# A change to a kernel

A Trainium2 kernel in Tile. Each change is traced through the code before it is run; then its result is given, and at the end why.

## The inputs

From the reference program:

~~~python
D_MODEL = 1024
BATCH = 1
SEQ = 256
DEPTH = 2
CHUNK = 64
Q_BLOCK = 128
HEAD_DIM = 64
FOX_HEADS = 8
FOX_DIM = FOX_HEADS * HEAD_DIM
GLA_HEADS = 4
GLA_DK = 64
GLA_DV = 128
GLA_QK = GLA_HEADS * GLA_DK
GLA_V = GLA_HEADS * GLA_DV
GLA_RANK = 16
GLA_TAU = 16.0
MIX_WIDTH = FOX_DIM + GLA_V
IN_COLS = 3 * FOX_DIM + FOX_HEADS + 2 * GLA_QK + 2 * GLA_V + GLA_RANK
S5_GROUP = 16
S5_GROUPS = D_MODEL // S5_GROUP
S5_STATE = 64
D_FF = 2816
N_EXPERTS = 8
TOP_K = 2
EXPERT_FF = 2816
N_EVEN = (DEPTH + 1) // 2
N_ODD = DEPTH // 2
EPS = 1e-6
kernel_name = "fox_gla_s5_moe_adaln_hybrid"
~~~

The reference program's inputs, by name, type and shape:

~~~text
x: float32 [1, 256, 1024]
c: float32 [1, 1024]
e_norm_mix: float32 [1, 1024]
e_mod_mix_w: float32 [1, 1024, 3072]
e_mod_mix_b: float32 [1, 3072]
e_w_in: float32 [1, 1024, 3096]
e_fox_fb: float32 [1, 8]
e_gla_w2: float32 [1, 16, 256]
e_gla_b2: float32 [1, 256]
e_gla_norm: float32 [1, 128]
e_w_o: float32 [1, 1024, 1024]
e_norm_ffn: float32 [1, 1024]
e_mod_ffn_w: float32 [1, 1024, 3072]
e_mod_ffn_b: float32 [1, 3072]
e_ffn_gate: float32 [1, 1024, 2816]
e_ffn_up: float32 [1, 1024, 2816]
e_ffn_down: float32 [1, 2816, 1024]
o_norm_mix: float32 [1, 1024]
o_mod_mix_w: float32 [1, 1024, 3072]
o_mod_mix_b: float32 [1, 3072]
o_w_in: float32 [1, 1024, 1024]
o_lam_re: float32 [1, 64, 64]
o_lam_im: float32 [1, 64, 64]
o_log_dt: float32 [1, 64]
o_b_re: float32 [1, 64, 64, 16]
o_b_im: float32 [1, 64, 64, 16]
o_c_re: float32 [1, 64, 16, 64]
o_c_im: float32 [1, 64, 16, 64]
o_d_skip: float32 [1, 1024]
o_w_glu: float32 [1, 1024, 1024]
o_w_o: float32 [1, 1024, 1024]
o_norm_ffn: float32 [1, 1024]
o_mod_ffn_w: float32 [1, 1024, 3072]
o_mod_ffn_b: float32 [1, 3072]
o_router: float32 [1, 1024, 8]
o_exp_gate: float32 [1, 8, 1024, 2816]
o_exp_up: float32 [1, 8, 1024, 2816]
o_exp_down: float32 [1, 8, 2816, 1024]
final_norm: float32 [1024]
~~~

## The kernel

This version passes the check below. Parts that the changes do not touch are left out, as marked.

~~~python
import math
from contextlib import ExitStack
import numpy as np
import concourse.bass as bass
import concourse.tile as tile
from concourse import mybir
F32 = mybir.dt.float32
F32R = mybir.dt.float32r
I32 = mybir.dt.int32
AF = mybir.ActivationFunctionType
OP = mybir.AluOpType
AX = mybir.AxisListType
D = 1024
S = 256
NCH = D // 128
# ... lines 16 to 27 left out
def make_consts():
# ... lines 29 to 52 left out
    c[:, C_LOW:C_LOW + 64] = np.tril(np.ones((8, 8)), -1).reshape(64)
    return c
START = (0, 2, 2, 2, 2, 0)
MODS = ("mod", "mod half")
# ... lines 57 to 63 left out
def layout(inputs):
    r = {n: np.ascontiguousarray(inputs[n]) for n in _INS}
    col = lambda v: v.reshape(-1, 128).T
    c = make_consts()
    c[:, C_C:C_C + 8] = col(inputs["c"])
    r["consts"] = c
    r["vecs"] = np.concatenate([inputs[m.replace("mod", "norm")].reshape(-1, 128) for m in NORMS]
# ... lines 71 to 78 left out
    s[:, S_B2:S_B2 + 2] = col(inputs["e_gla_b2"])
    s[:, S_GN:S_GN + 128] = inputs["e_gla_norm"].reshape(1, 128)
    r["smalls"] = s
    st = lambda z: z.reshape(32, 2, 64).transpose(1, 2, 0).reshape(128, 32)
# ... lines 83 to 90 left out
    z5 = z[..., 2 * D:2 * D + 512].reshape(NE, NCH, 128, D)
    z2 = z[..., 2 * D + 512:].reshape(NE, 4, 2, 128, 512).transpose(0, 1, 3, 2, 4).reshape(NE, 4, 128, D)
# ... lines 93 to 97 left out
class Stream:
    def __init__(self, b, hl_bufs, width, look):
# ... lines 100 to 102 left out
        self.loaded = self.prepped = self.taken = 0
        self.raw, self.hl = {}, {}
        self.waiting = self.split = 0
# ... lines 106 to 110 left out
    def add(self, key, src, kind="w"):
        self.specs.append((key, src, kind))
    def load(self, n):
        self.fill(n)
    def slot(self, name):
        slot = self.free.pop(0)
        if slot[1] is None:
            return slot[0], slot
        return slot[0].tile([128, self.width], F32, name=name, tag=slot[1], bufs=max(slot[2], 1)), slot
    def lend(self, tile, once=True):
        self.free += [(tile[:, i], None, 0 if once else -1) for i in range(tile.shape[1])]
    def fill(self, limit=1 << 30):
        b = self.b
        while self.loaded < min(limit, len(self.specs)) and self.free:
            i = self.loaded
            key, src, kind = self.specs[i]
            if kind == "raw" and not self.ready:
                return
            self.free = [s for s in self.free if i <= self.until.get(s[1], i)]
            if not self.free:
                return
            t, slot = self.slot(f"raw{i}")
            if kind == "custom":
                t = src(t)
            elif kind == "raw":
                b.nc.sync.dma_start(out=t, in_=src())
                t = t.unsqueeze(1)
            else:
                a, n = src.shape[1], src.shape[2]
                t = t[:, :a * n].rearrange("p (a n) -> p a n", a=a)
                b.nc.sync.dma_start(out=t, in_=src)
            self.raw[i] = (t, slot)
            self.loaded += 1
    def prep_next(self, later=False):
        b, nc = self.b, self.b.nc
        i = self.prepped
# ... lines 147 to 154 stand in the diff
            slots = [x for x in self.hl_slots if i <= self.until.get(x[1], i)]
            pool, tag, bufs = slots[self.split % len(slots)]
            self.split += 1
            hl = pool.tile([128, 2, self.width], F32R, name=f"hl{i}", tag=tag, bufs=bufs)
            hi = hl[:, 0, :a * n].rearrange("p (a n) -> p a n", a=a)
            lo = hl[:, 1, :a * n].rearrange("p (a n) -> p a n", a=a)
            nc.scalar.activation(hi, raw, AF.Copy)
            self.hl[i] = (hi, lo)
            self.waiting += 1
        self.prepped += 1
        def rest():
            if kind not in MODS:
                nc.vector.tensor_tensor(out=lo, in0=raw, in1=hi.bitcast(F32), op=OP.subtract)
            if slot[2]:
                self.free.append(slot)
            self.fill()
        if later:
            return rest
        rest()
    def raw_next(self):
        return self.prepped < len(self.specs) and self.specs[self.prepped][2] == "raw"
    def take_raw(self, key):
        i = self.taken
        assert self.specs[i][0] == key and self.prepped == i, (self.specs[i][0], key)
        self.taken = self.prepped = i + 1
        return self.raw.pop(i)
    def release(self, slots):
        self.free += [s for s in slots if s[2]]
        self.fill()
    def take(self, key, ahead=True):
        while self.specs[self.taken][2] in MODS:
            if self.prepped <= self.taken:
                self.prep_next()
            self.taken += 1
        assert self.specs[self.taken][0] == key, (self.specs[self.taken][0], key)
        while self.prepped < len(self.specs) and not self.raw_next() and (
                self.prepped <= self.taken or ahead and self.waiting < self.look + 1):
            self.prep_next()
        hl = self.hl.pop(self.taken)
        self.taken += 1
        self.waiting -= 1
        return hl
class Trunk:
    def __init__(self, tc, ins, out, dbg=None):
        self.tc, self.nc, self.ins, self.out = tc, tc.nc, ins, out
        self.dbg = dbg or {}
        self.u, self.sched, self.npsum = 0, {}, 0
    def dump(self, name, ap):
        if name in self.dbg:
            self.nc.sync.dma_start(out=self.dbg[name], in_=ap)
    def on(self, u, fn):
        assert u > self.u
        self.sched.setdefault(u, []).append(fn)
    def after(self, n, fn):
        if not n:
            return fn()
        self.on(self.u + n, fn)
    def tick(self):
        self.u += 1
        for fn in self.sched.pop(self.u, []):
            fn()
    def flush(self):
        while self.sched:
            for fn in self.sched.pop(min(self.sched)):
                fn()
    def ps(self, shape=None):
        self.npsum += 1
        return self.psum.tile(shape or [128, 512], F32, name=f"ps{self.npsum}", tag="ps", bufs=self.nps)
    def mm3(self, out, lh, ll, rh, rl, start, stop):
        mm = self.nc.tensor.matmul
# ... lines 225 to 243 stand in the diff
        if (sec, i) == (1, 0):
            self.acc = self.keep.tile([128, D], F32, name=f"acch{h}", tag="acc", bufs=2)
        acc = self.acc[:, 512 * sec:512 * sec + 512]
        for j in range(2):
            k = 2 * i + j
            if k == 0:
                nc.vector.tensor_scalar(out=acc, in0=raw[:, j, :], scalar1=self.csil[:, k:k + 1], scalar2=None,
                                        op0=OP.mult)
            else:
                nc.vector.scalar_tensor_tensor(out=acc, in0=raw[:, j, :], scalar=self.csil[:, k:k + 1], in1=acc,
                                               op0=OP.mult, op1=OP.add)
    def mod_half_end(self, m, h):
        nc = self.nc
        p = self.ps()
        for j in range(32):
            q = 32 * (j % 4)
            nc.tensor.matmul(p[q:q + 32, j // 4:j // 4 + 1], self.acc[:, 32 * j:32 * j + 32], self.ones[:, 0:1],
                             start=True, stop=True)
        ks = slice(4 * h, 4 * h + 4)
        col = self.keep.tile([128, 8], F32, name=f"colh{h}", tag=f"colh{h}", bufs=1)
        nc.vector.tensor_tensor(out=col[:, 4:8], in0=p[:, 4:8], in1=self.normw[m][:, ks], op=OP.mult)
        nc.vector.tensor_tensor(out=col[:, 4:8], in0=col[:, 4:8], in1=self.modb[m, 1][:, ks], op=OP.add)
        nc.vector.tensor_tensor(out=col[:, 0:4], in0=p[:, 0:4], in1=self.modb[m, 0][:, ks], op=OP.add)
# ... lines 267 to 285 stand in the diff
    def gate_diag(self, m):
        nc, col = self.nc, self.cols[m, 2]
        self.gd = []
        for h in range(2):
            d = self.keep.tile([128, 4, 128], F32, name="gdiag", tag="t2k", bufs=4)
            for j in range(4):
                nc.vector.tensor_scalar(out=d[:, j, :], in0=self.ident, scalar1=col[:, 4 * h + j:4 * h + j + 1],
                                        scalar2=None, op0=OP.mult)
            self.gd.append(d)
    def gate_mm(self):
        self.gp = []
        for d in self.gd:
            p = self.ps()
            for j in range(4):
                self.nc.tensor.matmul(p[:, 128 * j:128 * j + 128], self.ones, d[:, j, :], start=True, stop=True)
            self.gp.append(p)
    def gate_out(self, tag="gate"):
        self.gate = self.keep.tile([128, D], F32, name="gate", tag=tag, bufs=1)
        for h in range(2):
            self.nc.scalar.copy(self.gate[:, 512 * h:512 * h + 512], self.gp[h])
    def square(self, tt, h, junk):
        nc = self.nc
        if h == 0:
            self.ss[tt] = self.keep.tile([128, 3], F32, name="ss", tag="ss", bufs=4)
        nc.scalar.activation(junk, self.X[:, tt, 512 * h:512 * h + 512], AF.Square, scale=1.0 / math.sqrt(D),
# ... lines 311 to 318 left out
    def norm_diag(self, tt):
        if tt == 0:
            t = self.keep.tile([128, 2, 128], F32, name="rd", tag="xn", bufs=1)
            self.rd = [t[:, 0], t[:, 1]]
        (self.nc.vector if tt else self.nc.gpsimd).tensor_scalar(out=self.rd[tt], in0=self.ident, scalar1=self.r[tt], scalar2=None, op0=OP.mult)
    def hT_tiles(self):
        hh = self.keep.tile([128, NCH, S], F32R, name="hT_hi", tag="hT_hi", bufs=1)
        hl = self.keep.tile([128, NCH, S], F32R, name="hT_lo", tag="hT_lo", bufs=1)
        return hh, hl
    def norm_T(self, tt, ks=range(NCH)):
        if ks[0] == 0:
            self.pT[tt] = []
        for k in ks:
            if k in (ks[0], 2, 6):
                p = self.ps([128, 4, 128])
# ... lines 334 to 338 left out
    def modulate(self, m):
        nc = self.nc
        hh, hl = self.h = self.hT_tiles()
        def step(tt, c2, act=None):
            ts = slice(128 * tt, 128 * tt + 128)
            h = self.keep.tile([128, 2, 128], F32, name="hf", tag="t2k", bufs=4)
# ... lines 345 to 353 left out
            (nc.scalar.copy if act == 3 else nc.vector.tensor_copy)(hh[:, sl, ts], h)
            nc.vector.tensor_tensor(out=hl[:, sl, ts], in0=h, in1=hh[:, sl, ts].bitcast(F32), op=OP.subtract)
        return step
    def ws_units(self, key, n, hh, hl, bank, units=None, ahead=True):
# ... lines 358 to 378 left out
    def out_proj(self, key, hh, hl, m, step, hold=False, last=2):
        banks = [[self.ps() for _ in range(2)] for _ in range(2)]
        self.after(2, lambda: self.gate_diag(m))
        self.after(4, self.gate_mm)
        self.after(5, self.gate_out)
# ... lines 384 to 394 left out
    def closing(self, parts, banks, step, hold=False):
        nc, st = self.nc, self.st
        while st.specs[st.prepped][2] in MODS:
            st.prep_next()
        lo = (lambda: None) if st.raw_next() else st.prep_next(later=True)
        for n in range(4):
# ... lines 401 to 405 left out
            y = self.keep.tile([128, 512], F32, name="yg", tag="t2k", bufs=4)
# ... lines 407 to 439 left out
    def mixer(self):
        nc, at = self.nc, self.at
        v, a = nc.vector, nc.scalar
        hh, hl = self.h
# ... lines 444 to 446 left out
        on = lambda u, fn: self.on(u0 + u, fn)
        banks = {}
        st = self.st
        for key, i in (("fq", 0), ("fq", 1), ("fk", 0), ("fk", 1), ("gq", 0), ("gk", 0)):
# ... lines 451 to 453 left out
            if key == "gk":
                while st.prepped < 23:
                    st.prep_next()
                self.mod_half_end("e_mod_mix", 1)
            banks[key, i] = self.ps([128, 2, S])
# ... lines 459 to 463 left out
        def ws(key, nb, name, scale):
            t = at.tile([128, 2 * nb, S], F32, name=name, tag=name)
            for i in range(nb):
                bank = banks[key, i]
                self.ws_units((key, i), 2, hh, hl, bank, (1,))
                if scale is None:
                    a.copy(t[:, 2 * i:2 * i + 2, :], bank)
# ... lines 471 to 473 left out
        def ts(key, name, func):
            t = at.tile([128, 2, 512], F32, name=name, tag=name)
            banks = [self.ps() for _ in range(2)]
# ... lines 477 to 524 left out
    def decay_in(self):
        nc = self.nc
        self.pz = self.ps([128, 2, S])
# ... lines 528 to 531 left out
        nc, at = self.nc, self.at
# ... lines 533 to 540 left out
    def gate_act(self, i):
        nc, at = self.nc, self.at
# ... lines 543 to 548 left out
        nc.scalar.activation(x, x, AF.Ln, bias=self.ones[:, 0:1])
    def gate_sum(self):
        nc, at = self.nc, self.at
# ... lines 552 to 558 left out
        nc, at, cs = self.nc, self.at, self.cst
# ... lines 560 to 570 left out
    def level(self, l):
        nc, at, bl = self.nc, self.at, self.bl
# ... lines 573 to 579 left out
        if l <= 64:
            mid = B[:, :, 0, l - 1:l].to_broadcast([128, 256 // l, l])
# ... lines 582 to 586 left out
        else:
# ... lines 588 to 592 left out
            sub(e4[:, :, 0, :], t01.to_broadcast([128, 2, 64]), c4[:, :, 0, :])
            sub(e4[:, :, 1, :], tot[:, :, 1, :].to_broadcast([128, 2, 64]), c4[:, :, 1, :])
            nc.vector.tensor_copy(e4[:, :, 2, :], c4[:, :, 2, :])
            nc.vector.tensor_tensor(out=e4[:, :, 3, :], in0=tot[:, :, 2, :].to_broadcast([128, 2, 64]),
# ... lines 597 to 603 left out
    def gla_scores(self, par, part):
        nc, at = self.nc, self.at
# ... lines 606 to 613 left out
        bk = self.gb[par, part] = self.ps()
# ... lines 615 to 640 left out
    def gla_mask(self, par, part):
        nc, at = self.nc, self.at
        bk = self.gb.pop((par, part))
        AT = self.AT.rearrange("p (b r) t c -> p r b t c", r=2)
        if part == 0:
            AXv = self.AX.rearrange("p (b r) c -> p r b c", r=2)
            nc.scalar.copy(AXv[:, par], bk[:, 0:256].rearrange("p (b c) -> p b c", b=2))
            v2 = bk[:, 256:512].rearrange("p (b t c) -> p b t c", b=2, t=2)
            for b in range(2):
                nc.scalar.copy(AT[0:64, par, b, :, 64:128], v2[0:64, b])
            return
        if part == 1:
            v3 = bk[:, 0:128].rearrange("p (b t c) -> p b t c", b=2, t=2)
            for b in range(2):
                for q in (0, 64):
                    nc.scalar.copy(AT[q:q + 32, par, b, :, q + 32:q + 64], v3[q:q + 32, b])
            self.gdl[par] = at.tile([128, 4, 32, 6], F32, name="dl", tag="dl", bufs=2)
        dl = self.gdl[par]
        for j in range(3 * part - 3, 3 * part):
            c = 128 + 128 * (j % 3)
            nc.vector.tensor_tensor(out=dl[:, :, :, j], in0=bk[:, c:c + 128].rearrange("p (n c) -> p n c", c=32),
                                    in1=self.lvl[:, j, :].unsqueeze(1).to_broadcast([128, 4, 32]), op=OP.mult)
# ... lines 663 to 665 left out
    def gla_place(self, par):
# ... lines 667 to 669 left out
        for i in range(4):
            for b in range(2):
                R = slice(32 * i, 32 * i + 32)
                (nc.scalar.copy if b else nc.vector.tensor_copy)(AT[R, par, b, :, R], dv[R, b])
    def gla_pv(self):
        nc = self.nc
        self.go = [self.ps([128, 4, 128]) for _ in range(2)]
# ... lines 677 to 684 left out
        nc, at = self.nc, self.at
# ... lines 686 to 691 left out
    def gla_ss(self):
# ... lines 693 to 695 left out
        nc.gpsimd.tensor_tensor(out=ss[:, 8:16], in0=ss[:, 0:8], in1=self.mhalf.to_broadcast([128, 8]), op=OP.pow)
    def gla_norm(self):
        nc = self.nc
        sg = self.gg.rearrange("p t (h c) -> p t h c", h=4)
        nc.vector.tensor_tensor(out=sg.rearrange("p t h c -> p (t h) c"), in0=sg.rearrange("p t h c -> p (t h) c"),
                                in1=self.gnorm.unsqueeze(1).to_broadcast([128, 8, 128]), op=OP.mult)
# ... lines 702 to 707 left out
    def gla_T(self):
        nc = self.nc
        self.gt = []
        for h2 in range(2):
            p = self.ps([128, 2, S])
            for j in range(2):
                for t in range(2):
                    nc.tensor.transpose(p[:, j, 128 * t:128 * t + 128], self.sg[:, t, 2 * h2 + j, :], self.ident)
# ... lines 716 to 723 left out
    def fox_begin(self):
        kp, at = self.keep, self.at
# ... lines 726 to 734 left out
    def fox_scores(self, par, which):
        nc = self.nc
        P = slice(64 * par, 64 * par + 64)
        for i in which:
            w, hps = (128, range(4)) if i == 0 else (S, range(2 * i - 2, 2 * i))
            rows = slice(0, 128) if i == 0 else slice(128, 256)
            b = self.ps([128, 512 // w, w])
# ... lines 742 to 745 left out
    def fox_mask(self, par, which):
        nc = self.nc
        ca = self.cst[:, C_CAUS:C_CAUS + 128]
        for i in which:
            b, w = self.fb_banks.pop((par, i)), self.fox_view(par, i)
            if i:
                nc.scalar.copy(w[:, :, 0:128], b[:, :, 0:128])
            d = slice(0, 128) if i == 0 else slice(128, 256)
            n = 4 if i == 0 else 2
            nc.vector.tensor_tensor(out=w[:, :, d], in0=b[:, :, d], in1=ca.unsqueeze(1).to_broadcast([128, n, 128]),
# ... lines 756 to 779 left out
    def fox_T(self, hp):
        nc = self.nc
        for q in range(2):
            h = 2 * hp + q
            pt = self.ps()
            nc.tensor.transpose(pt[:, 0:128], self.P0[:, h, :], self.ident)
            nc.tensor.transpose(pt[:, 128:256], self.P1[:, h, 0:128], self.ident)
            nc.tensor.transpose(pt[:, 256:384], self.P1[:, h, 128:256], self.ident)
            self.PT[h] = pt
    def fox_Tout(self, hp):
        nc = self.nc
        for q in range(2):
            h = 2 * hp + q
            t = self.at.tile([128, 384], F32, name="PT", tag="PT", bufs=4)
            (nc.vector.tensor_copy if q else nc.scalar.copy)(t, self.PT[h][:, :384])
            self.PT[h] = t
    def fox_PV(self, hp):
        nc = self.nc
        o = self.ps()
        for q in range(2):
            h = 2 * hp + q
            R, t = slice(64 * q, 64 * q + 64), self.PT.pop(h)
            nc.tensor.matmul(o[R, 0:256], self.fv[:, 0, 64 * h:64 * h + 64], t[:, 0:256], start=True, stop=False)
            nc.tensor.matmul(o[R, 128:256], self.fv[:, 1, 64 * h:64 * h + 64], t[:, 256:384], start=False, stop=True)
        self.fo[hp] = o
    def fox_out(self, hp):
        self.parts(self.mh[:, hp, :], self.ml[:, hp, :], self.fo.pop(hp)[:, 0:256])
    def ffn(self):
        nc, kp = self.nc, self.keep
        hh, hl = self.h
        down = [[self.ps() for _ in range(2)] for _ in range(2)]
        nb = FF // 256
        hid = {}
        def gate_up(i):
            g = self.ps([128, 2, S])
            self.ws_units(("fg", i), 2, hh, hl, g)
            s = kp.tile([128, 2, S], F32, name="fsil", tag="t2k", bufs=4)
            self.after(G1, lambda: nc.scalar.activation(s, g, AF.Silu))
            u = self.ps([128, 2, S])
            self.ws_units(("fu", i), 2, hh, hl, u)
            h = kp.tile([128, 2, S], F32, name="fh", tag="t2k", bufs=4)
            self.after(G2, lambda: nc.vector.tensor_tensor(out=h, in0=u, in1=s, op=OP.mult))
            hid[i] = h
        def split(i, hi, lo):
# ... lines 824 to 827 left out
            self.after(hi, lambda: nc.scalar.activation(a, h, AF.Copy))
            self.after(lo, lambda: nc.vector.tensor_tensor(out=b, in0=h, in1=a.bitcast(F32), op=OP.subtract))
        def down_u(i):
            a, b = hid.pop(i)
# ... lines 832 to 842 left out
        for i in range(1, nb):
            if i == nb - 1:
                self.after(1, lambda: self.gate_diag("e_mod_ffn"))
                self.after(3, self.gate_mm)
                self.after(4, self.gate_out)
# ... lines 848 to 850 left out
        a, b = hid.pop(nb - 1)
# ... lines 852 to 882 left out
    def s5_tables(self, u0):
        nc, s5, kp, I = self.nc, self.s5, self.keep, self.ins
# ... lines 885 to 887 left out
        on = lambda u, fn: self.on(u0 + u, fn)
# ... lines 889 to 897 left out
        st = {}
# ... lines 899 to 940 left out
        def c_expand():
            for h in range(2):
                P = slice(64 * h, 64 * h + 64)
                a.copy(st["Cx"][P, 0, :, h, :], bc[P, 2])
                a.activation(st["Cx"][P, 1, :, h, :], bc[P, 3], AF.Copy, scale=-1.0)
        B = lambda z, n=16: z.unsqueeze(2).to_broadcast([128, z.shape[1], n])
# ... lines 947 to 969 left out
        def hc_out(q, t):
            sl = slice(8 * q, 8 * q + 8)
            for h in range(2):
                P = slice(64 * h, 64 * h + 64)
                Hv = self.H[P].rearrange("p r i (t h k) -> p r i t h k", t=4, h=2)
                a.copy(Hv[:, sl, 0, t, h, :], st["HC"][P, t % 2, 0])
                a.activation(Hv[:, sl, 1, t, h, :], st["HC"][P, t % 2, 1], AF.Copy, scale=-1.0)
        def expand(u):
            for i in range(2):
                for h in range(2):
                    P = slice(64 * h, 64 * h + 64)
                    (v.tensor_copy if h else a.copy)(
                        st["X"][P, i].rearrange("p r t h k -> p (r t) h k")[:, :, h, :],
                        st["GC"][P, i, 4 * u:4 * u + 4].rearrange("p r t k -> p (r t) k"))
        def g_T(i):
            p = st["gT"] = self.ps([128, 4, 128])
            for r in range(4):
                nc.tensor.transpose(p[:, r, :], st["X"][:, i, r].rearrange("p t h k -> p (t h k)"), self.ident)
        def g_out(q, u, i):
            r0 = 8 * q + 4 * u
            (v.tensor_copy if i else a.copy)(self.G[:, r0:r0 + 4, i, :], st["gT"])
        def lag(q, u):
            p = st["lg"] = self.ps()
            for r in range(4):
                for i in range(2):
                    nc.tensor.matmul(p[32 * r:32 * r + 32, 0:128],
                                     st["Cx"][:, i, 8 * q + 4 * u + r].rearrange("p h k -> p (h k)"),
                                     st["X"][:, i, r].rearrange("p t h k -> p (t h k)"), start=(i == 0),
                                     stop=(i == 1))
        def lag_out():
# ... lines 1000 to 1012 stand in the diff
            tt(R[96:128], R[96:128], d[96:128], OP.add)
            for t, s0, d0, n in ((3, 0, 0, 128), (2, 32, 0, 32), (2, 64, 32, 32), (2, 96, 64, 32), (1, 64, 0, 64),
                                 (0, 96, 0, 32)):
                (v.tensor_copy if n > 32 else a.copy)(self.L[d0:d0 + n, sl, 32 * t:32 * t + 32], R[s0:s0 + n])
        def e_begin():
            E = self.E = s5.tile([128, 2, 32, 64], F32, name="E", tag="E")
            c4 = st["c4"] = s5.tile([128, 4, 32], F32, name="s5c4")
            tt(c4[:, 0], co, co, OP.mult)
            tt(c4[:, 1], si, si, OP.mult)
            tt(c4[:, 0], c4[:, 0], c4[:, 1], OP.subtract)
            v.scalar_tensor_tensor(out=c4[:, 1], in0=co, scalar=2.0, in1=si, op0=OP.mult, op1=OP.mult)
            tt(c4[:, 2], c4[:, 0], c4[:, 0], OP.mult)
            tt(c4[:, 3], c4[:, 1], c4[:, 1], OP.mult)
            tt(c4[:, 2], c4[:, 2], c4[:, 3], OP.subtract)
            v.scalar_tensor_tensor(out=c4[:, 3], in0=c4[:, 0], scalar=2.0, in1=c4[:, 1], op0=OP.mult, op1=OP.mult)
            g.memset(E[:, 0, :, 0:1], 1.0)
            g.memset(E[:, 1, :, 0:1], 0.0)
            g.tensor_copy(E[:, 0, :, 1:2], c4[:, 2].unsqueeze(2))
            g.tensor_copy(E[:, 1, :, 1:2], c4[:, 3].unsqueeze(2))
        def e_double(k):
            E, c4 = self.E, st["c4"]
# ... lines 1034 to 1045 left out
            on(4 + i, fn)
        on(9, lambda: (alloc_G(), gc(0), c_expand()))
        on(10, lambda: alloc_H())
        def alloc_G():
            self.G = s5.tile([128, 32, 2, 128], F32, name="G", tag="G")
        def alloc_H():
            self.H = s5.tile([128, 32, 2, 128], F32, name="H", tag="H")
            for q in range(4):
                g.memset(self.H[:, 8 * q:8 * q + 8], 0.0)
        self.L = s5.tile([128, 32, 128], F32, name="L", tag="L")
        st["Cx"] = s5.tile([128, 2, 32, 2, 16], F32, name="Cx", tag="E")
        st["X"] = s5.tile([128, 2, 4, 4, 2, 16], F32, name="s5x", tag="s5m", bufs=2)
        m = s5.tile([128, 1024], F32, name="s5m", tag="s5m", bufs=2)
        st["HC"] = m[:, 0:512].rearrange("p (a b c d) -> p a b c d", a=2, b=2, c=8)
        st["tmp"] = [m[:, 512 + 128 * i:640 + 128 * i] for i in range(2)]
        st["Rs"] = m[:, 768:1024].rearrange("p (r c) -> p r c", r=8)
        for z in (st["Cx"], st["X"], self.L):
            g.memset(z, 0.0)
        PER, T0 = 10, 14
        for q in range(4):
            t0 = T0 + PER * q
            if q:
# ... lines 1068 to 1080 stand in the diff
        t0 = T0 + PER * 4 - 1
        on(t0, e_begin)
        for i, k in enumerate((2, 4, 8, 16, 32)):
            on(t0 + 1 + i, lambda k=k: e_double(k))
    def s5_core(self):
        nc, kp = self.nc, self.keep
        v, g, a = nc.vector, nc.gpsimd, nc.scalar
        tt = lambda o, x, y, op, e=v: e.tensor_tensor(out=o, in0=x, in1=y, op=op)
        hh, hl = self.h
        Us = [self.s5.tile([128, 16, 64], F32, name=f"U{i}", tag="s5m", bufs=2) for i in range(2)]
        self.yf = kp.tile([128, NCH, S], F32, name="yf", tag="xn", bufs=1)
        st = {}
        T = lambda n: kp.tile([128, 8, 64], F32, name=n, tag="t2k", bufs=4)
        def u_out(q, bank):
            src = bank.rearrange("p m (c t) -> p m c t", t=4)
            U = st["U", q] = Us[q // 2][:, 8 * (q % 2):8 * (q % 2) + 8, :]
            Uv = U.rearrange("p (m j) c -> p m j c", j=4)
            for j in range(4):
                for t in range(4):
                    a.copy(Uv[32 * t:32 * t + 32, :, j, :], src[32 * j:32 * j + 32, :, :, t])
        def state_in(q):
            st["bu", q] = bu = [self.ps([128, 8, 64]) for _ in range(2)]
# ... lines 1103 to 1107 left out
        def pre(q):
            sl = slice(8 * q, 8 * q + 8)
            dec = st["dec", q] = decs[:, q % 2]
            g.tensor_copy(dec, self.r4[:, sl].unsqueeze(2).to_broadcast([128, 8, 64]))
            g.memset(dec[:, :, 0:1], 0.0)
            sr = st["sr", q] = kp.tile([128, 2, 8, 64], F32, name="sr", tag="acc", bufs=2)
            g.memset(sr[:, :, :, 0:1], 0.0)
        F = lambda z: z.rearrange("p r c -> p (r c)")
        def rotate(q):
            sl = slice(8 * q, 8 * q + 8)
            bu = st.pop(("bu", q))
# ... lines 1119 to 1126 left out
        def scan(q):
            sl = slice(8 * q, 8 * q + 8)
            dec, sr = st.pop(("dec", q)), st["sr", q]
            co, si = self.E[:, 0, sl, :], self.E[:, 1, sl, :]
            m1, m2, m3, m4 = st.pop(("m", q))
# ... lines 1132 to 1139 left out
        def state_out(q):
            y = st["y", q] = self.ps([128, 8, 64])
            sr = st.pop(("sr", q))
# ... lines 1143 to 1153 left out
        def gelu2(q):
            y, k = st.pop(("y", q)), st.pop(("k", q))
# ... lines 1156 to 1171 left out
        for q in range(4):
            bank = self.ps([128, 2, S])
# ... lines 1174 to 1185 left out
        self.gb = [self.ps([128, 2, S]) for _ in range(4)]
# ... lines 1187 to 1203 left out
    def glu(self, q):
        nc, kp = self.nc, self.keep
# ... lines 1206 to 1215 left out
    def logits(self):
        nc = self.nc
        A, sh = self.cols["o_mod_ffn", 1], self.cols["o_mod_ffn", 0]
        self.hr = [self.keep.tile([128, NCH, 128], F32, name=f"hr{t}", tag="acc", bufs=2) for t in range(2)]
        def step(t, c2):
# ... lines 1221 to 1227 left out
            if (t, c2) == (1, 3):
                self.xn = self.keep.tile([128, 2, D], F32, name="xn", tag="xn", bufs=1)
# ... lines 1230 to 1233 left out
    def warm(self, n):
        if not n:
            return
        p = self.ps()
        for _ in range(n):
            self.nc.tensor.matmul(p[:, 0:128], self.ones, self.ident, start=True, stop=True)
    def route(self):
        nc, kp, ex = self.nc, self.keep, self.ex
        v, a, g = nc.vector, nc.scalar, nc.gpsimd
        tt = lambda o, x, y, op, e=v: e.tensor_tensor(out=o, in0=x, in1=y, op=op)
        lend = lambda pool, n, name, tag, bufs: self.st.lend(pool.tile([128, n, D], F32, name=name, tag=tag, bufs=bufs),
# ... lines 1245 to 1250 left out
        lg = self.ps()
# ... lines 1252 to 1257 left out
        lend(kp, 1, "rawa", "acc", 2)
        self.y = kp.tile([128, D], F32, name="y", tag="acc", bufs=2)
# ... lines 1260 to 1268 left out
        for t in range(2):
            x, y = (l[:, t].unsqueeze(i).to_broadcast([128, 8, 8]) for i in (1, 2))
# ... lines 1271 to 1278 left out
        p = self.ps()
# ... lines 1280 to 1282 left out
        nc.tensor.matmul(p[:, 8:16], self.ones, sel[:, 0, :], start=False, stop=True)
        nc.tensor.matmul(p[:, 16:24], self.ones, sel[:, 0, :], start=True, stop=False)
        nc.tensor.matmul(p[:, 16:24], self.ones, sel[:, 1, :], start=False, stop=True)
# ... lines 1286 to 1293 left out
        x, y = (cm.unsqueeze(i).to_broadcast([128, 8, 8]) for i in (1, 2))
# ... lines 1295 to 1303 left out
        tt(M, rank.unsqueeze(1).to_broadcast([128, 8, 8]), iota.unsqueeze(2).to_broadcast([128, 8, 8]), OP.is_equal)
        tt(mt[:, 0], M, iota.unsqueeze(1).to_broadcast([128, 8, 8]), OP.mult)
# ... lines 1306 to 1309 left out
        self.st.ready = True
# ... lines 1311 to 1313 left out
        def by_place(o, z, mt):
            for t in range(2):
                tt(mt[:, t], M, z[:, t].unsqueeze(1).to_broadcast([128, 8, 8]), OP.mult)
# ... lines 1317 to 1321 left out
        def over():
            m2 = kp.tile([128, 8, 8], F32, name="rmt2", tag="t2k", bufs=4)
            tt(m2, M.rearrange("p a b -> p b a"), self.cst[:, C_CAP:C_CAP + 8].unsqueeze(1).to_broadcast([128, 8, 8]),
# ... lines 1325 to 1332 left out
        steps = (
# ... lines 1334 to 1344 left out
            lambda: tt(e1, e1, m1.to_broadcast([128, 2, 8]), OP.mult),
            lambda: tt(e2, e2, m2.to_broadcast([128, 2, 8]), OP.mult),
# ... lines 1347 to 1360 left out
    def gather(self, e, part):
        n = 32 * CAPS[e]
        p = self.gat[part] = self.ps([128, 4, 128])[:, :, :n]
# ... lines 1364 to 1368 left out
    def gather_out(self, e, part):
        nc, p = self.nc, self.gat.pop(part)
# ... lines 1371 to 1379 left out
    def back(self, e):
        p = self.bk = self.ps()
        for t in range(2):
            self.nc.tensor.transpose(p[:, 128 * t:128 * t + 128], self.P[e][:, t, :], self.ident)
# ... lines 1384 to 1386 left out
    def back_out(self, e):
# ... lines 1388 to 1390 left out
        self.nc.scalar.copy(w, self.bk[:, 256:257])
# ... lines 1392 to 1397 left out
    def rows_hi(self, e, x):
        n = 32 * CAPS[e]
        h = self.keep.tile([128, 512], F32R, name="yh", tag="t2k", bufs=4)[:n]
        self.yp[x] = [h]
        self.nc.scalar.activation(h, self.y[:n, 512 * x:512 * x + 512], AF.Copy, scale=self.w[e][:n])
    def rows_lo(self, e, x):
        n = 32 * CAPS[e]
        l = self.keep.tile([128, 512], F32R, name="yl", tag="t2k", bufs=4)[:n]
# ... lines 1406 to 1408 left out
    def scatter(self, e, i, p=None):
        t, x = divmod(i, 2)
        p = self.sc[i] = self.ps() if p is None else p
        for n, y in enumerate(self.yp[x]):
            self.nc.tensor.matmul(p, self.B[e][:32 * CAPS[e], t, :], y, start=(n == 0), stop=(n == 1))
    def scatter_out(self, e, i):
        t, x = divmod(i, 2)
        X = self.X[:, t, 512 * x:512 * x + 512]
        self.nc.vector.tensor_tensor(out=X, in0=self.sc.pop(i), in1=X, op=OP.add)
    def experts(self):
        nc, ex, st, mm = self.nc, self.ex, self.st, self.nc.tensor.matmul
# ... lines 1420 to 1423 left out
        bank = lambda n: self.psum.tile([128, 512], F32, name=n, tag=n, bufs=1)
        gu, dn = [bank(f"gu{i}") for i in range(4)], [bank(f"dn{i}") for i in range(2)]
        self.gu, self.dn = gu, dn
        def group(e, units, emit):
            for u, key in enumerate(units):
                raw, slot = st.take_raw(key)
                for i in range(CAPS[e]):
                    emit(i, u, raw[:, 0])
                st.release([slot])
                self.run_queue()
        def gate_up(e, b):
            xT = self.xT[e]
            def wide(o):
                def emit(i, k, raw):
                    for j in range(4):
                        mm(gu[i][cg(j), o:o + 256], xT[:, k, cg(i)], raw[:, 256 * j:256 * j + 256],
                           start=(o == 0 and k == 0), stop=(o > 0 and k == NCH - 1))
                return emit
            def rest(i, u, raw):
                for h in range(2):
                    for j in range(4):
                        w = raw[:, 512 * h + 128 * j:512 * h + 128 * j + 128]
# ... lines 1446 to 1464 left out
        def trans(e, b):
            for x in range(0, CAPS[e], 2):
                n = min(2, CAPS[e] - x)
                p = self.ps([128, 2, 256])
                for i in range(n):
                    nc.tensor.transpose(p[:, i, 0:128], eh[:, x + i, 0:128], self.ident)
                    if b < 2:
                        nc.tensor.transpose(p[:, i, 128:256], eh[:, x + i, 128:256], self.ident)
                    else:
                        nc.tensor.transpose(p[:, i, 128:192], eh[64:128, x + i, 128:256], self.ident[64:128, 64:128])
                w = 256 if b < 2 else 192
                (nc.vector.tensor_copy if x else nc.scalar.copy)(hT[:, x:x + n, 0:w], p[:, :n, 0:w])
        def down(e, b):
            n = 8 if b < 2 else 6
            def emit(i, f, raw):
                c = (128 * (f % 2) + 32 * (f // 2)) if b < 2 else 32 * f
                for j in range(4):
                    mm(dn[i // 2][cg(j), 256 * (i % 2):256 * (i % 2) + 256], hT[:, i, c:c + 32],
                       raw[:, 256 * j:256 * j + 256], start=(b == f == i % 2 == 0),
                       stop=(b == 2 and f == n - 1 and (i % 2 == 1 or i == CAPS[e] - 1)))
            group(e, [("down", e, b, f) for f in range(n)], emit)
# ... lines 1486 to 1518 left out
        self.fin, _ = st.slot("fin")
        nc.sync.dma_start(out=self.fin, in_=self.ins["final_norm"].rearrange("(o d) -> o d", o=1)
                          .to_broadcast([128, D]))
# ... lines 1522 to 1530 left out
    def overflow(self):
        nc, kp, ex, I = self.nc, self.keep, self.ex, self.ins
# ... lines 1533 to 1536 left out
        with self.tc.If(self.most > 0):
            for first in (0.0, 128.0):
                v.memset(cur, 1.0)
                with self.tc.For_i(0, NE, 1) as e:
# ... lines 1541 to 1545 left out
                    for i, z in enumerate((self.pos, self.gates)):
                        v.tensor_tensor(out=tmp, in0=z, in1=oh.unsqueeze(1).to_broadcast([128, 2, 8]), op=OP.mult)
# ... lines 1548 to 1558 left out
                    for k in range(NCH):
                        p = self.ps()
# ... lines 1561 to 1564 left out
                    p = self.ps()
                    B = kp.tile([128, 2, 128], F32, name="oB", tag="t2k", bufs=4)
                    for t in range(2):
                        nc.tensor.transpose(p[:, 128 * t:128 * t + 128], P[:, t, :], self.ident)
                    v.tensor_copy(B.rearrange("p t j -> p (t j)"), p[:, 0:256])
                    dn = self.dn
                    raw = lambda n: self.rawpool.tile([128, D], F32, name=n, tag="raw", bufs=4)
                    w3 = lambda n, f: (I[n][0, bass.ds(e, 1), :, 128 * f:128 * f + 128]
                                       .rearrange("o (k p) f -> p (o k) f", p=128))
                    for f in range(FF // 128):
                        wg, wu, wd = raw("og"), raw("ou"), raw("od")
# ... lines 1576 to 1578 left out
                        nc.sync.dma_start(out=wd, in_=I["o_exp_down"][0, bass.ds(e, 1), 128 * f:128 * f + 128, :]
                                          .rearrange("o p d -> p (o d)"))
                        b = self.ps()
# ... lines 1582 to 1595 left out
                    for t in range(2):
                        for x in range(2):
                            hs = slice(512 * x, 512 * x + 512)
                            p = self.ps()
# ... lines 1600 to 1602 left out
    def run_queue(self):
        todo, self.queue = self.queue, []
        for e in todo:
# ... lines 1606 to 1610 left out
    def finish(self):
        nc, kp = self.nc, self.keep
# ... lines 1613 to 1619 left out
        for t in range(2):
            for x in range(2):
# ... lines 1622 to 1624 left out
                self.square(t, x, self.ps())
# ... lines 1626 to 1634 left out
    def order(self):
        st, I = self.st, self.ins
        self.mods = []
        def mod(m, secs):
            w = I[f"{m}_w"][0]
            for sec in secs:
                for k in range(NCH):
                    yield ((m, sec, k), w[128 * k:128 * k + 128, sec * D:(sec + 1) * D].unsqueeze(1), "mod")
        def half(h):
            w = I["e_mod_mix_w"][0]
            for sec in (1, 0):
                for i in range(4):
                    c0 = sec * D + 512 * h
                    yield ((h, sec, i), w[256 * i:256 * i + 256, c0:c0 + 512].rearrange("(k p) f -> p k f", p=128),
                           "mod half")
# ... lines 1650 to 1653 left out
        for e in half(0):
            st.add(*e)
        rest = list(half(1))
        for (key, i, c0), n in zip(cols, START):
            st.add(*colunit(key, i, 0, c0))
            for _ in range(n):
                st.add(*rest.pop(0))
        assert not rest
        rest = list(mod("e_mod_mix", (2,))) + list(mod("e_mod_ffn", (0, 1, 2)))
        per, fr = 24 / 21.0, [0.0]
        def mix(key, ap):
            st.add(key, ap)
            fr[0] += per
            while fr[0] >= 1 and rest:
                fr[0] -= 1
                st.add(*rest.pop(0))
        for key, i, c0 in cols:
# ... lines 1671 to 1682 left out
        rest += list(mod("o_mod_mix", (0, 1, 2))) + list(mod("o_mod_ffn", (0, 1, 2)))
# ... lines 1684 to 1710 left out
        for e in range(NE):
            for b in range(3):
                if b < 2:
                    for n in ("o_exp_gate", "o_exp_up"):
                        for k in range(NCH):
                            st.add((n, e, b, k), lambda n=n, e=e, b=b, k=k: self.unit(
                                I[n][0], e, slice(128 * k, 128 * k + 128), slice(D * b, D * b + D)), "raw")
                else:
                    for k in range(12):
                        st.add(("rest", e, b, k), lambda e=e, k=k: self.unit(I["o_exp_rest"], e, k), "raw")
                if (e, b) != (0, 0):
                    self.down_units(*((e, b - 1) if b else (e - 1, 2)))
        self.down_units(NE - 1, 2)
    def unit(self, w, p, *at):
        if p not in self.place:
            self.place[p] = self.nc.values_load(self.ci[0:1, p:p + 1], min_val=0, max_val=NE - 1,
                                                engines=[mybir.EngineType.SP],
                                                skip_runtime_bounds_check_because="a rank of the eight experts")
        w = w[(bass.ds(self.place[p], 1),) + at]
        return w.rearrange("o p d -> p (o d)")
    def down_units(self, e, b):
        for f in range(8 if b < 2 else 6):
            r0 = D * b + 128 * f
            self.st.add(("down", e, b, f), lambda e=e, r0=r0: self.unit(self.ins["o_exp_down"][0], e,
                                                                        slice(r0, r0 + 128)), "raw")
    def build(self):
        tc, nc, I = self.tc, self.nc, self.ins
        with ExitStack() as ctx:
            self.keep = ctx.enter_context(tc.tile_pool(name="keep", bufs=1))
            self.rawpool = ctx.enter_context(tc.tile_pool(name="raw", bufs=1))
# ... lines 1741 to 1747 stand in the diff
            self.order()
            at = ExitStack()
            self.at = at.enter_context(tc.tile_pool(name="at", bufs=1))
            self.setup()
            self.start()
            self.mixer()
            self.out_proj("e_w_o", self.mh, self.ml, "e_mod_mix", lambda: self.modulate("e_mod_ffn"))
            self.flush()
            self.dump("x1", self.X)
            at.close()
            self.st.look = 2
            with tc.tile_pool(name="s5", bufs=1) as self.s5:
                self.s5_tables(self.u)
                self.ffn()
                self.flush()
                self.dump("x2", self.X)
                core = self.s5_core()
                next(core)
                self.flush()
            self.ex = ctx.enter_context(tc.tile_pool(name="ex", bufs=1))
            self.wr = self.ex.tile([128, NCH, NE], F32, name="wrt")
            nc.gpsimd.dma_start(out=self.wr, in_=I["o_router"][0].rearrange("(k p) e -> p k e", p=128))
# ... lines 1770 to 1774 left out
            for n in ("hT_hi", "hT_lo"):
                self.st.lend(self.keep.tile([128, 2, D], F32, name=n, tag=n, bufs=1), False)
# ... lines 1777 to 1780 left out
            psum.close()
            self.psum, self.nps = ctx.enter_context(tc.tile_pool(name="psumx", bufs=1, space=bass.MemoryType.PSUM)), 2
            self.experts()
            self.finish()
    def setup(self):
        nc, I, kp = self.nc, self.ins, self.keep
        self.cst = kp.tile([128, N_CONST], F32, name="cst")
        nc.scalar.dma_start(out=self.cst[:, C_C:C_C + 8], in_=I["consts"][:, C_C:C_C + 8])
        self.csil = kp.tile([128, 8], F32, name="csil")
        nc.scalar.activation(self.csil, self.cst[:, C_C:C_C + 8], AF.Silu)
        nc.scalar.preload_act_table_set("natural_log_exp_and_others")
        self.ident = self.cst[:, C_ID:C_ID + 128]
        self.ones = self.cst[:, C_ONE:C_ONE + 128]
# ... lines 1794 to 1796 left out
    def start(self):
        nc, I, kp = self.nc, self.ins, self.keep
        st, q = self.st, nc.sync.dma_start
        vec = self.at.tile([128, 128], F32, name="vec")
        self.X = kp.tile([128, 2, D], F32, name="X")
# ... lines 1802 to 1810 left out
        st.hl_slots = st.hl_slots + [(self.at, "hl1", 1)]
        st.look = 3
        for t in ("mh", "ml"):
            t = self.at.tile([128, 2, D], F32, name=t + "0", tag=t)
# ... lines 1815 to 1820 left out
        p = self.ps()
        nc.tensor.transpose(p[:, 0:128], vec, self.ident)
# ... lines 1823 to 1826 left out
        for i, m in enumerate(NORMS):
            self.normw[m] = nw[:, i]
            for sec in range(3):
                self.modb[m, sec] = mb[:, i, sec]
# ... lines 1831 to 1846 left out
        for tt in range(2):
            for k in range(4, 8, 2):
                c = slice(128 * k - 512, 128 * k - 256)
                nc.scalar.copy(xT[:, tt, c].rearrange("p (k t) -> p k t", k=2), self.pb[tt, k])
# ... lines 1851 to 1861 left out
        nc, I, at = self.nc, self.ins, self.at
# ... lines 1863 to 1874 left out
    def small_parts(self):
        nc = self.nc
        t = self.keep.tile([128, 2, D], F32R, name="smallw", tag="xn", bufs=1)
# ... lines 1878 to 1882 left out
    def small_product(self, ks, p=None):
        hh, hl = self.h
        wh, wl = self.small_hl
        p = p or self.ps()
# ... lines 1887 to 1897 left out
def kernel(**inputs):
# ... lines 1899 to 1902 left out
    for name, a in layout(inputs).items():
        arrays[f"in_{name}_dram"] = a
        ins[name] = nc.dram_tensor(f"in_{name}_dram", a.shape, mybir.dt.from_np(a.dtype), kind="ExternalInput").ap()
    out = nc.dram_tensor("out_0_dram", (1, S, D), F32, kind="ExternalOutput").ap()
# ... lines 1907 to 1910 left out
~~~

## The check

Each version is built for the chip and then run in the instruction-level simulator with its race detector on. The run must end, and the outputs must be finite and agree with the reference within bounds. A version can fail by a data race, a semaphore race, a deadlock, NaN or inf, wrong values, a read of memory that it has not written, or a refusal by the build. The simulator fills memory that was never written with NaN and refuses most reads of bytes that still belong to an earlier tile. Tile gives a tile its slot at its first write; tiles of one tag take their slots in the order in which the code first writes them, while other ready work may be reordered; a deadlock over slots is found when the kernel is built.

## Change 1, to the kernel above

~~~diff
--- before.py
+++ after.py
@@ -147,8 +147,10 @@
         key, src, kind = self.specs[i]
         raw, slot = self.raw.pop(i)
         if kind == "mod":
-            b.mod_unit(key, raw)
-        elif kind == "mod half":
+            self.prepped += 1
+            b.mod_unit(key, raw, slot)
+            return lambda: None
+        if kind == "mod half":
             b.mod_half(key, raw)
         else:
             a, n = raw.shape[1], raw.shape[2]
@@ -225,19 +227,24 @@
         mm(out, lh, rh, start=start, stop=False)
         mm(out, lh, rl, start=False, stop=False)
         mm(out, ll, rh, start=False, stop=stop)
-    def mod_unit(self, key, raw):
+    def mod_unit(self, key, raw, slot):
         m, sec, k = key
-        nc = self.nc
         raw = raw.rearrange("p a n -> p (a n)")
-        if k == 0:
-            self.acc = self.keep.tile([128, D], F32, name=f"acc{m}{sec}", tag="acc", bufs=2)
-            nc.vector.tensor_scalar(out=self.acc, in0=raw, scalar1=self.csil[:, 0:1], scalar2=None, op0=OP.mult)
-        else:
-            nc.vector.scalar_tensor_tensor(out=self.acc, in0=raw, scalar=self.csil[:, k:k + 1], in1=self.acc,
-                                           op0=OP.mult, op1=OP.add)
-        acc = self.acc
-        if k == NCH - 1:
-            self.after(2, lambda: self.mod_end(m, sec, acc))
+        def emit():
+            if k == 0:
+                self.acc = self.psum.tile([128, 512], F32, name=f"mc{m}{sec}", tag="mc", bufs=1)
+            for j in range(4):
+                self.nc.tensor.matmul(self.acc[32 * j:32 * j + 32, 0:256], self.csil[:, k:k + 1].to_broadcast([128, 32]),
+                                      raw[:, 256 * j:256 * j + 256], start=(k == 0), stop=(k == NCH - 1))
+            self.st.release([slot])
+            if k == NCH - 1:
+                acc = self.acc
+                self.mod_row(acc)
+                self.after(1, lambda: self.mod_end(m, sec, acc[:, 256:512]))
+        self.after(1, emit)
+    def mod_row(self, acc):
+        self.row = self.keep.tile([128, 256], F32, name="mrow", tag="acc", bufs=2)
+        self.nc.scalar.copy(self.row, acc[:, 0:256])
     def mod_half(self, key, raw):
         h, sec, i = key
         nc = self.nc
@@ -267,19 +274,19 @@
         for k in range(4 * h, 4 * h + 4):
             for sec in range(2):
                 self.colk[m, sec, k] = col[:, 4 * sec + k % 4:4 * sec + k % 4 + 1]
-    def mod_end(self, m, sec, acc):
+    def mod_end(self, m, sec, p):
         nc = self.nc
-        p = self.ps()
-        for j in range(4 * NCH):
-            q = 32 * (j % 4)
-            nc.tensor.matmul(p[q:q + 32, j // 4:j // 4 + 1], acc[:, 32 * j:32 * j + 32], self.ones[:, 0:1],
+        for h in range(2):
+            nc.tensor.matmul(p[:, 4 * h:4 * h + 4], self.row[:, 128 * h:128 * h + 128], self.ident[:, 0:128:32],
                              start=True, stop=True)
         col = self.keep.tile([128, NCH], F32, name=f"col{m}{sec}", tag=f"col{m}{sec}", bufs=1)
+        v = lambda x: x.rearrange("p (j h) -> p j h", h=2)
+        p = p[:, :NCH].rearrange("p (h j) -> p j h", h=2)
         if sec == 1:
-            nc.vector.tensor_tensor(out=col, in0=p[:, :NCH], in1=self.normw[m], op=OP.mult)
+            nc.vector.tensor_tensor(out=v(col), in0=p, in1=v(self.normw[m]), op=OP.mult)
             nc.vector.tensor_tensor(out=col, in0=col, in1=self.modb[m, 1], op=OP.add)
         else:
-            nc.vector.tensor_tensor(out=col, in0=p[:, :NCH], in1=self.modb[m, sec], op=OP.add)
+            nc.vector.tensor_tensor(out=v(col), in0=p, in1=v(self.modb[m, sec]), op=OP.add)
         self.cols[m, sec] = col
         for k in range(NCH):
             self.colk[m, sec, k] = col[:, k:k + 1]
@@ -1000,13 +1007,13 @@
             st["lgs"] = st["tmp"][1]
             a.copy(st["lgs"], st["lg"][:, 0:128])
         def lag_T(u):
-            if u == 0:
-                st["R"] = self.ps([128, 8, 32])
-            nc.tensor.transpose(st["R"].rearrange("p r c -> p (r c)")[:, 128 * u:128 * u + 128], st["lgs"], self.ident)
+            st["R"] = self.ps()
+            nc.tensor.transpose(st["R"][:, 0:128], st["lgs"], self.ident)
+        def lag_Tout(u):
+            a.copy(st["Rs"][:, 4 * u:4 * u + 4].rearrange("p r c -> p (r c)"), st["R"][:, 0:128])
         def l_out(q):
             sl = slice(8 * q, 8 * q + 8)
             R = st["Rs"]
-            a.copy(R, st["R"])
             d = kp.tile([128, 8, 32], F32, name="s5d", tag="t2k", bufs=4)
             tt(d[96:128], self.ident[96:128, 96:128].unsqueeze(1).to_broadcast([32, 8, 32]),
                dsk[96:128, sl].unsqueeze(2).to_broadcast([32, 8, 32]), OP.mult)
@@ -1068,13 +1075,16 @@
                 on(t0 - 5, lambda q=q: gc(q))
             on(t0, lambda: expand(0))
             on(t0 + 1, lambda: g_T(0))
-            on(t0 + 2, lambda q=q: (g_out(q, 0, 0), g_T(1), lag(q, 0)))
-            on(t0 + 3, lambda q=q: (g_out(q, 0, 1), lag_out(), expand(1)))
-            on(t0 + 4, lambda q=q: (lag_T(0), g_T(0)))
-            on(t0 + 5, lambda q=q: (g_out(q, 1, 0), g_T(1), lag(q, 1)))
-            on(t0 + 6, lambda q=q: (g_out(q, 1, 1), lag_out()))
-            on(t0 + 7, lambda: lag_T(1))
-            on(t0 + 8, lambda q=q: l_out(q))
+            on(t0 + 2, lambda q=q: (g_out(q, 0, 0), g_T(1)))
+            on(t0 + 3, lambda q=q: (g_out(q, 0, 1), lag(q, 0)))
+            on(t0 + 4, lambda q=q: (lag_out(), expand(1)))
+            on(t0 + 5, lambda: lag_T(0))
+            on(t0 + 6, lambda: (lag_Tout(0), g_T(0)))
+            on(t0 + 7, lambda q=q: (g_out(q, 1, 0), g_T(1)))
+            on(t0 + 8, lambda q=q: (g_out(q, 1, 1), lag(q, 1)))
+            on(t0 + 9, lag_out)
+            on(t0 + 10, lambda: lag_T(1))
+            on(t0 + 11, lambda q=q: (lag_Tout(1), l_out(q)))
             for t in range(4):
                 on(t0 + t, lambda q=q, t=t: hc(q, t))
                 on(t0 + 3 + t, lambda q=q, t=t: hc_out(q, t))
@@ -1741,7 +1751,7 @@
             self.hlpool = self.rawpool
             ctx.enter_context(tc.manual_schedule())
             psum = ExitStack()
-            self.psum, self.nps = psum.enter_context(tc.tile_pool(name="psum", bufs=1, space=bass.MemoryType.PSUM)), 8
+            self.psum, self.nps = psum.enter_context(tc.tile_pool(name="psum", bufs=1, space=bass.MemoryType.PSUM)), 7
             self.r, self.pb, self.colk, self.cols, self.normw, self.modb, self.ss, self.pT = {}, {}, {}, {}, {}, {}, {}, {}
             self.st = Stream(self, 3, 1024, 2)
             self.st.slots(self.rawpool, "raw", 4)
~~~

### Trace

1. The diff in order.
- `prep_next`: a "mod" unit now calls `mod_unit(key, raw, slot)` and returns, so its raw slot is no longer freed there.
- `mod_unit`: DVE accumulation becomes four PE matmuls per unit, one tick later, into PSUM tag "mc" with bufs=1. `release([slot])` follows.
- `mod_row`: ScalarE copies columns 0:256 into a keep tile of tag "acc".
- `mod_end`: two matmuls into columns 256:264 of the same bank, with permuted reads.
- `lag_T`, `lag_Tout` and the s5 timetable: R becomes a short-lived bank.
- `nps` goes from 8 to 7.

2. Are the matmuls legal and right? The stationary operand is `self.csil[:, k:k + 1].to_broadcast([128, 32])`, so K=128 and M=32. The moving operand is [128,256] and the output is quadrant j, columns 0:256. For j=0, 1 and 3 the sources are 0:256, 256:512 and 768:1024. Each `start=(k == 0)` clears only its own quadrant of the bank, by the Trainium skill's PSUM page, so the four groups do not disturb each other. After k=7 each row of quadrant j holds elements 256j to 256j+255.

3. Does `mod_end` put columns in the right place? `ident[:, 0:128:32]` selects rows 0, 32, 64 and 96. So p[m, 4h+j] is element 256j+128h+m, which is chunk 2j+h. `p[:, :NCH].rearrange("p (h j) -> p j h", h=2)` is paired with `v(col)` as "(j h)", index 2j+h. For j=3, h=1 this is p column 7 and col column 7; for j=1, h=0 it is p column 1 and col column 2. The mapping holds. Its start flag clears bits of finished sums only, and the row copy was emitted earlier.

4. Banks: "ps" takes 7 and "mc" takes 1, which is 8 of 8. `psum.close()` precedes psumx, so that pool is not affected.

5. The s5 timetable for q=0, t0=14. `lag(q,0)` is at 17, then `lag_out` and `expand(1)` at 18, so X is rewritten after its read. `lag_T(0)` at 19 is registered before the next q's `gc`, also at 19. `lag_Tout(0)` is at 20, `lag(q,1)` at 22, `lag_out` at 23, `lag_T(1)` at 24 and `l_out` at 25. The next `expand(0)` is at 24, after the read at 22. At tick 24, `lag_T(1)` is registered before the next `hc(q,0)`, so lgs is read before any reuse of tmp. For q=3, t0=44: the last read of Cx is at 52, and `e_begin` writes E (tag "E") at 14+39=53. `l_out` is at 55 and E does not touch Rs. These orders close.

6. Raw slots: can a mod's slot be held so long that `self.raw.pop(i)` finds nothing? A take in steady state preps one weight and at most two mods ahead of it. Two held mods out of at least four slots leave room, and `emit` releases at the next tick, after its matmuls. The full slot list is left out; nothing printed shows starvation.

7. "mc" has a single slot. Is the old tile always finished in PE order before the next section's k=0 matmul? If k=7 is prepped in period u and the next k=0 in period u+1, then tick u+1 runs emit k=7, which registers `mod_end` at u+2. The k=0 emit is appended to u+2 afterwards. `mod_end` comes first, so that case is sound. The dangerous case is k=7 and the next k=0 prepped in one period.

8. Does the stream ever place those two together? `per, fr = 24 / 21.0, [0.0]` and `while fr[0] >= 1 and rest`. In exact arithmetic per is 8/7, and mix 7 would reach 2.0 and emit mods 7 and 8 (k=6, 7), with mod 9 alone at mix 8. The arithmetic is double precision, though. 8·2^52 leaves remainder 2 modulo 7, so per is rounded down to 8/7 − (2/7)·2^-52. Sums below 2 are multiples of 2^-52 and exact.

9. Run by hand: mix 1 gives 1.142857, one mod, remainder 1/7 less a little. Mixes 2 to 6 give one mod each. Mix 7 gives 2 − 2·2^-52, below 2: one mod (mod 7, k=6), remainder just below 1. Mix 8 gives 2.142857: two mods, numbers 8 and 9. `rest` begins with `mod("e_mod_mix", (2,))`, eight units, so mod 8 is k=7 of that section and mod 9 is k=0 of ("e_mod_ffn", 0). The same happens at mix 15: mods 16 and 17, again k=7 and k=0. Lines 1671 to 1682 are left out, but `fr` starts at 0 and each `mix` call adds one weight.

10. Does one take prep both? In `take`, the loop stops once a weight has raised `waiting` to look+1, which is before the mods behind it. The next take preps mod 8, mod 9 and the next weight in a single loop with no `tick` inside. Both run `self.after(1, emit)` with the same `self.u`, so both land in sched[u+1]. A larger burst through `closing` or an ahead=False take would only join them further.

11. Tick u+1: emit k=7 issues its four matmuls and `mod_row`, then `self.after(1, lambda: self.mod_end(...))` registers u+2. Next in the same list, emit k=0 creates a second "mc" tile and its first matmul writes it. The first tile is still to be written by `mod_end`'s PE matmuls at u+2 and read by DVE. Its slot is released only after those accessors. With bufs=1 the k=0 matmul waits for that release, while `mod_end`'s matmuls stand behind it on PE. The Trainium skill says matmuls start and complete in program order, and the kernel enters `tc.manual_schedule()`. The wait is circular. `flush` does not help, as it runs a popped list to its end before taking the later entry.

12. Did the old code meet this? It had "acc" with bufs=2 and took its `self.ps()` bank inside `mod_end`, so an early k=0 used the second acc tile. The single slot is new.

13. Weighing: arithmetic, bank contents and the s5 orders close. The finding is the slot cycle on "mc", met while the kernel is built at mods 8 and 9. The remaining doubt is the left-out part of `order` and of `ws_units`, which could separate the two units. The forecast is a deadlock over slots.

Verdict before the run: it deadlocks (chance of passing: 27 in 100).

### Result

The version deadlocked.

~~~text
DeadlockException: Deadlock detected!
Tile mce_mod_ffn0_863 (needed by I-864, InstMatmult from kernel.py::237) is waiting for a slot of tag 'mc' of pool 'psum' (bufs=1); all of that tag's slots are held by mce_mod_mix2_610.
Tile raw44_868 (needed by I-869, InstDMACopy from kernel.py::141) is waiting for a slot of tag 'raw1' of pool 'at' (bufs=1); all of that tag's slots are held by raw38_717.
Tile hl43_926 (needed by I-927, InstActivation from kernel.py::163) is waiting for a slot of tag 'hl' of pool 'raw' (bufs=3); all of that tag's slots are held by hl34_714, hl36_773, hl39_819.
If the tiles on a line above must be live at the same time, raise bufs= for their tag or give some of them another tag.
  line 1917, in kernel: with tile.TileContext(nc) as tc:
~~~

## Trying a fix

Step 11 found it: I-864, the first matmul of `mce_mod_ffn0_863`, waits for the `mc` slot of `mce_mod_mix2_610`, whose `mod_end` is emitted behind it. The `raw44_868` and `hl43_926` lines follow from the blocked PE. The old section must be closed before the new tile's first write.

~~~diff
--- before.py
+++ after.py
@@ -202,4 +202,5 @@
         self.dbg = dbg or {}
         self.u, self.sched, self.npsum = 0, {}, 0
+        self.open_mod = None
     def dump(self, name, ap):
         if name in self.dbg:
@@ -233,4 +234,5 @@
         def emit():
             if k == 0:
+                self.close_mod()
                 self.acc = self.psum.tile([128, 512], F32, name=f"mc{m}{sec}", tag="mc", bufs=1)
             for j in range(4):
@@ -241,6 +243,11 @@
                 acc = self.acc
                 self.mod_row(acc)
-                self.after(1, lambda: self.mod_end(m, sec, acc[:, 256:512]))
+                self.open_mod = (m, sec, acc[:, 256:512])
+                self.after(1, self.close_mod)
         self.after(1, emit)
+    def close_mod(self):
+        if self.open_mod is not None:
+            args, self.open_mod = self.open_mod, None
+            self.mod_end(*args)
     def mod_row(self, acc):
         self.row = self.keep.tile([128, 256], F32, name="mrow", tag="acc", bufs=2)
~~~

Each k=0 emit now closes a pending section before it asks for `mc`, so every access of the old tile precedes the new first write; the scheduled call then finds nothing. Mods 16 and 17 are covered too. No bank is added: 7 plus 1 stays 8. PE may wait for the row copy and the DVE reads, both emitted earlier. The remaining risk is a hidden shortage among the seven `ps` banks or on `acc`, in left-out code. Chance of passing: 77 in 100.

The patched version passed the check.

The pass confirms that closing the pending section first ends the cycle on `mc`, and that no shortage of `ps` or `acc` slots was hidden behind it; the patched version was not run on a chip. The patch cures the fault and gives up only the tick between `mod_row` and `mod_end` where k=0 follows in the same tick. "follow from the blocked PE" is likely rather than shown: it rests partly on left-out lines.

## Why change 1 failed

The deciding rule is Tile's: a tile's slot is free only after all its accessors, and the next tile of the tag asks for it at its first write. The message shows it; the order of emits comes from the code. Before the change, the sums of two sections could stand in two `acc` tiles, and `mod_end` took its own `self.ps()` bank, so a k=0 unit emitted early needed nothing that a pending `mod_end` still held.

On a chip. The build stops while the instructions are being ordered, so no program exists and nothing reaches a chip.

The trace in hindsight. The forecast of a deadlock was right and reached by the true cause. Steps 8 and 9 decided it, with steps 10 and 11 turning the shared period into the cycle.

The recount agrees: 8·2^52 leaves remainder 2 modulo 7, and mix 7 stops at 2 − 2·2^-52. With 22 entries before the mixing (8 + 6 + 8, if the left-out lines of `order` add none), mix 7, 8 and 9 sit at 34, 36 and 39, the numbers of `hl34`, `hl36` and `hl39` in the message, with mods 8 and 9 at 37 and 38. The result settles the doubt over the left-out part of `order` for this pair. The message does not show mods 16 and 17; the patched version passes with them. Step 6 on the slot list and step 5 on the `hc` body rest partly on left-out lines; the patched version, which alters neither, passed.

To carry over. When an accumulator moves to a tag with fewer slots (here bufs=1) and its last use is deferred, run the unit order by hand, in real floating point where it paces the units, and check whether a first write that needs the held slot can be emitted ahead of that deferred use on the same in-order engine.
